# A change to a kernel

A Trainium2 kernel in raw Bass. Each change is traced through the code before it is run; then its result is given, and at the end why.

## The inputs

From the reference program:

~~~python
D_MODEL = 1024
BATCH = 1
SEQ = 512
DEPTH = 2
DEC_BATCH = 1
DEC_SEQ = 256
PAST_LEN = 128
N_META = 16
RMS_EPS = 1e-6
NEG = -1e30
M_HEADS = 4
M_DK = 128
M_DV = 256
M_CHUNK = 64
M_PAD = M_CHUNK - N_META
M_QK_W = M_HEADS * M_DK
M_V_W = M_HEADS * M_DV
M_IN_W = 2 * M_QK_W + 2 * M_V_W + 4 * M_HEADS
D_HEADS = 8
D_HD = 64
D_QK_W = D_HEADS * 2 * D_HD
D_V_W = D_HEADS * 2 * D_HD
D_IN_W = 2 * D_QK_W + D_V_W
ROPE_THETA = 500000.0
ROPE_DIM = D_HD // 4
Q_BLOCK = 128
FF = -(-8 * D_MODEL // (3 * 256)) * 256
N_M_LAYERS = (DEPTH + 1) // 2
N_D_LAYERS = DEPTH // 2
kernel_name = "hybrid_bidir_mlstm_diffattn_encoder"
_drawn_inputs = setup_inputs
def setup_inputs(seed: int = 0) -> dict:
    key = jax.random.key(seed)
    ks = jax.random.split(key, 24)
    f32 = jnp.float32
    def nrm(k, shape, scale):
        return jax.random.normal(k, shape, f32) * scale
    fg_off = jnp.concatenate([jnp.zeros((M_HEADS,), f32), jnp.linspace(3.0, 6.0, M_HEADS, dtype=f32),
                              jnp.zeros((M_HEADS,), f32), jnp.linspace(3.0, 6.0, M_HEADS, dtype=f32)])
    return {
        "x_prompt": nrm(ks[0], (BATCH, SEQ, D_MODEL), 1.0),
        "x_sample": nrm(ks[1], (DEC_BATCH, DEC_SEQ, D_MODEL), 1.0),
        "meta_tokens": nrm(ks[2], (N_META, D_MODEL), 1.0),
        "norm_mix": 1.0 + nrm(ks[3], (DEPTH, D_MODEL), 0.05),
        "norm_ffn": 1.0 + nrm(ks[4], (DEPTH, D_MODEL), 0.05),
        "m_w_in": nrm(ks[5], (N_M_LAYERS, D_MODEL, M_IN_W), D_MODEL ** -0.5),
        "m_b_gate": fg_off[None, :] + nrm(ks[6], (N_M_LAYERS, 4 * M_HEADS), 0.1),
        "m_g_head": 1.0 + nrm(ks[7], (N_M_LAYERS, M_DV), 0.05),
        "m_w_out": nrm(ks[8], (N_M_LAYERS, M_V_W, D_MODEL), M_V_W ** -0.5),
        "d_w_in": nrm(ks[9], (N_D_LAYERS, D_MODEL, D_IN_W), D_MODEL ** -0.5),
        "d_g_q": 1.0 + nrm(ks[10], (N_D_LAYERS, D_HD), 0.05),
        "d_g_k": 1.0 + nrm(ks[11], (N_D_LAYERS, D_HD), 0.05),
        "d_lam_q1": nrm(ks[12], (N_D_LAYERS, D_HD), 0.1),
        "d_lam_k1": nrm(ks[13], (N_D_LAYERS, D_HD), 0.1),
        "d_lam_q2": nrm(ks[14], (N_D_LAYERS, D_HD), 0.1),
        "d_lam_k2": nrm(ks[15], (N_D_LAYERS, D_HD), 0.1),
        "d_g_sub": 1.0 + nrm(ks[16], (N_D_LAYERS, 2 * D_HD), 0.05),
        "d_w_out": nrm(ks[17], (N_D_LAYERS, D_V_W, D_MODEL), D_V_W ** -0.5),
        "ffn_w_in": nrm(ks[18], (DEPTH, D_MODEL, 2 * FF), D_MODEL ** -0.5),
        "ffn_w_out": nrm(ks[19], (DEPTH, FF, D_MODEL), FF ** -0.5),
    }
def setup_inputs(seed=0):
    import zlib
    import numpy as np
    out = dict(_drawn_inputs(seed))
    spreads = {}
    factors = {'d_lam_q2': 200.0, 'd_lam_q1': 2.996}
    for name, (base, spread) in spreads.items():
        noise = np.random.default_rng([zlib.crc32(name.encode()), seed]).standard_normal(out[name].shape)
        drawn = base * np.exp(spread * noise) if base else spread * noise
        out[name] = __import__('jax').numpy.asarray(drawn.astype(out[name].dtype))
    for name, factor in factors.items():
        out[name] = (out[name] * factor).astype(out[name].dtype)
    return out
~~~

## The kernel

This version passes the check below. Parts that the changes do not touch are left out, as marked.

~~~python
import math
from contextlib import ExitStack
import concourse.bass as bass
from concourse import mybir
F32 = mybir.dt.float32
F32R = mybir.dt.float32r
ALU = mybir.AluOpType
ACT = mybir.ActivationFunctionType
AX = mybir.AxisListType
P = 128
D = 1024
KT = D // P
META = 16
LENS = (META + 512, META + 256)
T = sum(LENS)
HT = T // 2
KP = KT // 2
SEGS = ((0, LENS[0] - META, META), (LENS[0] - META, T - 2 * META, LENS[0] + META))
TQ = T - 2 * META
# ... lines 20 to 23 left out
M_HEADS, M_DK, M_DV = 4, 128, 256
D_HEADS, D_HD = 8, 64
# ... lines 26 to 29 left out
TILES = [(s, t0, min(P, LENS[s] - a)) for s in (0, 1) for a in range(0, LENS[s], P)
         for t0 in (sum(LENS[:s]) + a,)]
START = (0, LENS[0])
OF_SEQ = ([0, 1, 2, 3, 4], [5, 6, 7])
SHORT = (4, 7)
HIGH_AGAIN, LOW_ROWS = slice(32, 32 + META), slice(64, 64 + META)
NT = len(TILES)
NQ = TQ // P
Q_SEQ = (0, 0, 0, 0, 1, 1)
# ... lines 39 to 47 left out
XT = 6
X_PAIR = (3, 1)
YL_AT = {OUT0: 2 * M_HEADS, MIX1: 2 * M_HEADS, OUT1: 2 * M_HEADS + D_HEADS, FFN1: 2 * M_HEADS + D_HEADS}
GATE_COLS = 2 * M_HEADS * M_DK + 2 * M_HEADS * M_DV
# ... lines 52 to 58 stand in the diff
BANK_OF = (BANK_R, BANK_Q, BANK_R, BANK_Z, BANK_R, BANK_Q, BANK_R)
OPENS = (0, 1, 3)
WIDTH = (HT, TQ // 2)
# ... lines 62 to 87 left out
ORDER = product_order()
NF = len(ORDER)
PLACE = {job: n for n, job in enumerate(ORDER)}
OUT_ORDER = [(s, j) for s, j in ORDER if s in OUT_OF]
RANK = {job: n for n, job in enumerate(OUT_ORDER)}
N_OUT = len(OUT_ORDER)
# ... lines 94 to 124 left out
MIXN, FFNN, GHEAD, GSUB, GQ, GK, BGATE = 0, 16, 32, 34, 35, 36, 37
NPAR = 38
IDENT, MASKF, ONEHOT, COMP, NCST, NCONST = 0, 128, 256, 260, 262, 390
# ... lines 128 to 145 left out
    for base in (0, D_HD):
# ... lines 147 to 151 left out
class Steps:
    def __init__(self, eng, sem):
        self.eng, self.sem, self.base, self.n = eng, sem, 0, 0
    def __call__(self, ins):
        ins.then_inc(self.sem, 1)
        self.n += 1
    def wait(self):
        self.eng.wait_ge(self.sem, self.base + self.n)
    def loop_start(self, i, per):
        self.entry = self.base + self.n
        self.base = i * per + self.entry
# ... lines 163 to 165 left out
        self.base, self.n = self.entry + count * per, 0
def trunk(nc, x_prompt, x_sample, meta_tokens, norm_mix, norm_ffn, m_w_in, m_b_gate, m_g_head, m_w_out,
# ... lines 168 to 170 left out
    with ctx:
        def sb(name, shape, dt=F32, where=None):
            return (where or ctx).enter_context(nc.sbuf_tensor(name, shape, dt))
        def sem(name):
            return ctx.enter_context(nc.semaphore(name))
# ... lines 176 to 184 left out
        cst = sb("cst", [P, NCST])
# ... lines 186 to 189 left out
        rs = sb("rs", [P, NT])
        epsc = small[:, 0:1]
# ... lines 192 to 196 left out
        ROW = 4 * T
        Y_AT = 23 * ROW
        WK_AT = Y_AT + 2 * KT * ROW
# ... lines 200 to 202 left out
        spare, = place(Y_AT, ("spare", [P, 2, KT, T], F32))
# ... lines 204 to 208 left out
        vh, wt, ce, dd, rd, maskb = place(SPLIT_X, ("vh", [P, NT, M_DV + 2], F32R), ("wt", [P, 5, LENS[0] + P], F32),
                                   ("ce", [P, NT, 4], F32), ("dd", [P, 2, 2], F32), ("rd", [P, 2, 2], F32),
                                          ("maskb", [P, P], F32))
        wtl, = place(SPLIT_X + 4 * NT * (M_DV + 2), ("wtl", [P, 5, LENS[0] + P], F32R))
        vl_parts = [y[:, KT - 2:KT, :].rearrange("p a b -> p (a b)")[:, 0:len(tiles) * (M_DV + 2)]
                    .rearrange("p (i c) -> p i c", i=len(tiles)) for y, tiles in zip((yh, yl), OF_SEQ)]
        h_kept = nc.dram_tensor("h_kept", (P, KP, T), F32, kind="Internal").ap()
        h_first_kept = nc.dram_tensor("h_first_kept", (P, 2, T), F32, kind="Internal").ap()
        maxima_kept = nc.dram_tensor("maxima_kept", (2, M_HEADS, T), F32, kind="Internal").ap()
        mrow, ce_all = place(WK_AT + 9 * ROW, ("mrow", [P, T], F32),
                             ("ce_all", [P, NT, 4, M_HEADS], F32))
        cq, ck, sq, sk, va, at = place(
# ... lines 221 to 227 stand in the diff
        sx = [place(0, (f"sx{layer}", [P, KP * NPROD, 2, WIDTH[layer]], F32R))[0] for layer in range(2)]
        FX_AT = tuple(4 * 2 * NPROD * KP * w for w in WIDTH)
# ... lines 230 to 250 left out
        ps = ctx.enter_context(nc.psum_tensor("ps", [P, 8, 512], F32))
        def pair(p, rows=P):
# ... lines 253 to 286 left out
        def pair_source(layer, b, j):
            first, second = half_of(layer, 0), half_of(layer, 1)
            even, odd = gate_up(layer, 2 * b), gate_up(layer, 2 * b + 1)
# ... lines 290 to 302 left out
        def score_base(j):
            return (j % 2) * 1024 + (512 - LENS[0] // 2 if j in OF_SEQ[0] else 0)
        def tile_of(x, k):
            return x[:, bass.ds(k, 1), :].rearrange("p a b -> p (a b)")
        ident = cst[:, IDENT:IDENT + P]
        cerow = wk[:, 8, :]
        q_sq, k_sq, swapped, v_raw = spare[:, 0, 6, 0:TQ], spare[:, 0, 7, :], spare[:, 1, 6, :], spare[:, 1, 7, :]
# ... lines 310 to 316 stand in the diff
        junk = wkf[:, JUNK:JUNK + P]
        def hn(i):
            at_col = {4: T, 7: T + M_DV}[i] if TILES[i][2] < P else 6 * T + (i - (i > 4)) * M_DV
            return wkf[:, at_col:at_col + M_DV]
        def on(odd, i):
            at_col = ON + (odd * NQ + i) * P
            return wkf[:, at_col:at_col + P]
        def prob(i, c):
            at_col = PROBS + (2 * (i % 2) + c) * LENS[0]
            return wkf[:, at_col:at_col + LENS[0]]
        acc_o = ps[:, 5, P:2 * P]
        TAIL = LENS[0] - 512
        def scores_of(i):
            keys = LENS[Q_SEQ[i]]
            if keys <= 512:
# ... lines 332 to 338 stand in the diff
        x_in = [sem(f"x_in{r}") for r in range(XT)]
        raw_in = [sem("raw_in0"), sem("raw_in1")]
# ... lines 341 to 369 left out
        out_read, hidden_ready = sem("out_read"), sem("hidden_ready")
# ... lines 371 to 375 left out
        maskb_in, attn_zeroed = sem("maskb_in"), sem("attn_zeroed")
        squares_taken = sem("squares_taken")
# ... lines 378 to 389 stand in the diff
        def sum_columns(layer, i, part):
            kind, at = PARTS[part]
# ... lines 392 to 423 left out
        def _(sp):
# ... lines 425 to 477 left out
            sp.dma_start(cst[:, :], consts[:, 0:NCST]).then_inc(consts_in, 16)
            for r in range(XT):
                src = x_prompt[0, r * P:(r + 1) * P, :] if r < 4 else x_sample[0, (r - 4) * P:(r - 3) * P, :]
                sp.dma_start(wkf[:, r * D:(r + 1) * D], src).then_inc(x_in[r], 16)
                if r == 0:
                    sp.dma_start(wkf[0:META, XT * D:(XT + 1) * D], meta_tokens).then_inc(meta_in, 16)
# ... lines 484 to 499 left out
            for hd in range(1, M_HEADS):
                for j in range(6):
                    n = MIX0 + hd * 6 + j
                    if j == 3:
                        sp.wait_ge(maxima_stored, 32)
                        sp.wait_ge(e_ready, hd * NT)
# ... lines 506 to 650 left out
        def _(pe):
# ... lines 652 to 840 left out
            def mlstm_head(hd, n, first=False, last=False):
# ... lines 842 to 854 left out
                def turn_v(c):
# ... lines 856 to 858 left out
                    for i, (_, t0, tz) in enumerate(TILES):
                        at_col = (i if i < 4 else {5: 4, 6: 5, 4: 6, 7: 7}[i]) * M_DV
# ... lines 861 to 864 left out
                def scores(j):
                    s, t0, tz = TILES[j]
# ... lines 867 to 874 left out
                    base, columns = score_base(j), LENS[s] // 2 if s == 0 else LENS[s]
                    for t, (k, q) in enumerate(((high_rows, high_rows), (high_rows, low_rows), (low_rows, high_rows))):
                        for a in range(0, LENS[s], columns):
                            mm = pe.matmul(flat(2)[0:tz, base + a:base + a + columns], k[:, 1, t0:t0 + tz],
                                           q[:, 0, START[s] + a:START[s] + a + columns], start=(t == 0), stop=(t == 2),
                                           skip_group_check=True)
                    mm.then_inc(s_ready, 1)
                def read_state(i):
                    s, t0, tz = TILES[i]
# ... lines 884 to 890 left out
                    for d in range(2):
                        js = [j for j in tiles if (j <= i if d == 0 else j >= i)]
                        for j in js:
                            sz = TILES[j][2]
# ... lines 895 to 899 left out
                            for t, (w, v) in enumerate(passes):
                                mm = pe.matmul(ps[0:tz, state_bank(i) + d, 0:M_DV + 2], w, v,
                                               start=(j == js[0] and t == 0), stop=(j == js[-1] and t == len(passes) - 1),
                                               skip_group_check=True)
# ... lines 904 to 938 left out
            with pe.Fori(0, M_HEADS - 2) as i:
                mlstm_head(i + 1, i * 6 + (MIX0 + 6))
# ... lines 941 to 978 stand in the diff
                else:
                    pe.wait_ge(va_ready, hd * 3 + 1)
                for q, i in enumerate(((0, 1, 2, 3), (5, 6, 4, 7))[part]):
                    _, t0, tz = TILES[i]
                    mm = pe.transpose(turn_bank[0:tz, q * P:(q + 1) * P], v_raw[:, t0:t0 + tz], ident)
                mm.then_inc(va_turned, 1)
            def turn_output(hd, odd, part):
                if part == 0:
                    pe.wait_ge(os_ready, hd + 1)
                else:
                    pe.wait_ge(ol_ready, hd + 1)
                a, b = O_PART[part]
                for i in range(a, b):
                    mm = pe.transpose(turn_bank[:, (i - a) * P:(i - a + 1) * P], on(odd, i), ident)
                mm.then_inc(o_turned, 1)
            def attn_scores(hd, odd, i, first=False):
                s = Q_SEQ[i]
                keys = LENS[s]
                if i == 0:
                    pe.wait_ge(kn_ready, hd + 1)
                if not (first and i == 0):
                    pe.wait_ge(probs_ready, hd * (2 * NQ) + 2 * i)
                both = scores_of(i)
                def component(c, a, b):
                    rows = slice(D_HD * c, D_HD * (c + 1))
                    return pe.matmul(both[:, c, a:b], wk[rows, odd, i * P:(i + 1) * P],
                                     wk[rows, 2 + odd, START[s] + a:START[s] + b], start=True, stop=True)
                if keys > 512:
                    between = ps[:, 1, :].rearrange("p (c k) -> p c k", c=512 // TAIL)[:, 0:512 // TAIL:512 // TAIL - 1, :]
                    pe.matmul(between, wk[:, odd, i * P:(i + 1) * P], kd[:, odd, :], start=True, stop=True,
                              skip_group_check=True)
                    component(0, 0, 512)
                    mm = component(1, TAIL, keys)
                else:
                    component(0, 0, keys)
# ... lines 1014 to 1031 stand in the diff
                                   start=(q == 0), stop=(j == js[-1]), skip_group_check=True)
                mm.then_inc(o_done, 1)
            def head(hd, odd, n, first=False, last=False):
                even = 1 - odd
                def keys_block(k0, k1):
                    if k0 == 0:
                        pe.wait_ge(acc_free, n)
                    run_block(n, even, 3, free=False, k0=k0, k1=k1)
# ... lines 1040 to 1043 left out
                def values_block(k0, k1, **kw):
                    if k0 == 0:
                        pe.wait_ge(acc_free, n + 2)
                    run_block(n + 2, even, 3, free=False, k0=k0, k1=k1, **kw)
                def beside(block, k0, k1, early, **kw):
                    if not last:
                        block(k0, k1, **kw)
                    elif early:
                        q, e0, e1 = early
                        if e0 == 0 and q < 3:
                            pe.wait_ge(acc_free, OUT1 + q)
                        elif e0 == 0:
                            pe.wait_ge(probs_ready, D_HEADS * 2 * NQ)
# ... lines 1057 to 1063 stand in the diff
                    pe.wait_ge(yl_ready, hd + (YL_AT[MIX1] - 1))
                    beside(keys_block, 0, 2, (0, 0, 2))
                turn_values(hd, n if not last else OUT1, 0)
                beside(keys_block, 3 if first else 2, 4, (0, 2, 4))
                turn_values(hd, n, 1)
                beside(keys_block, 4, 5, (0, 4, 5))
                turn_attention(hd, 0, first)
                beside(keys_block, 5, 8, (0, 5, 6))
                attn_scores(hd, odd, 2)
# ... lines 1073 to 1075 left out
                attn_scores(hd, odd, 3)
                attend(hd, odd, 1)
                beside(queries_block, 2, 6, (1, 3, 6))
                turn_attention(hd, 2, first)
                beside(queries_block, 6, 8, None, weave=key_sums(hd + 1, 6, hd * (2 * NQ) + 8))
                attn_scores(hd, odd, 4)
                attend(hd, odd, 2)
                beside(values_block, 0, 2, (2, 0, 3), weave=query_sums(hd + 1, 0))
                turn_attention(hd, 3, first)
# ... lines 1085 to 1106 stand in the diff
            for i, k in enumerate(LAST_ORDER):
                pe.wait_ge(xl_ready, KT + i + 1)
                for q, (w, x) in enumerate(((wh, xh), (wh, xl), (wl, xh))):
                    for half in range(2):
                        mm = pe.matmul(pair(2)[:, half, :], w[:, 0, k * P:(k + 1) * P], x[:, k, half * HT:(half + 1) * HT],
                                       start=(i + q == 0), stop=(i == KT - 1 and q == 2), skip_group_check=True)
                if i == KT - 1:
                    mm.then_inc(block_done, 1)
                    norm_ends(3)
            run_block(MIX1 + 1, 1, 1, tokens="inner")
            pe.wait_ge(norm_root, 3)
# ... lines 1118 to 1127 stand in the diff
                    head(it * 2 + (1 + sub), 1 - sub, it * 6 + (MIX1 + 6 + 3 * sub))
            head(D_HEADS - 1, 1, None, last=True)
            def whole(q, p, k0=0, k1=None):
                run_block(WHOLE1 + q, q, p, (yh, yl), tokens="packed", free=False, k0=k0, k1=k1)
            def rest(q, t, p):
                if t == 0:
                    pe.wait_ge(w_split, REST1 + q + 1)
                for k in range(EARLY_K, KT):
                    col = (4 * q + 2 * (k - EARLY_K) + t) * P
                    for w, x, part in ((wrh, yh, 0), (wrh, yl, 1), (wrl, yh, 2)):
                        for a, b, _ in SEGS:
                            mm = pe.matmul(flat(p)[:, a:b], w[:, col:col + P], x[:, k, a:b],
                                           start=(k == EARLY_K and part == 0), stop=(k == KT - 1 and part == 2),
                                           skip_group_check=True)
# ... lines 1142 to 1168 left out
        def _(ve):
            v = Steps(ve, vstep)
            def evacuate(n, p, dst):
                ve.wait_ge(block_done, n + 1)
                ve.tensor_tensor(two(dst), pair(p), two(rstd[:, :]), ALU.mult).then_inc(acc_free, 1)
            def evacuate_shared(n, p, dst):
                ve.wait_ge(block_done, n + 1)
                ve.tensor_tensor(dst[:, META:T], flat(p)[:, 0:T - META], rstd[:, META:T], ALU.mult)
                ve.tensor_tensor(dst[:, 0:META], flat(p)[:, 512:512 + META], rstd[:, 0:META], ALU.mult).then_inc(acc_free, 1)
            def evacuate_inner(n, p, dst, packed_rstd):
                ve.wait_ge(block_done, n + 1)
                if packed_rstd:
                    ve.tensor_tensor(dst, packed_acc(p), rstd[:, 0:TQ], ALU.mult).then_inc(acc_free, 1)
                else:
                    for a, b, t in SEGS:
                        ins = ve.tensor_tensor(dst[:, a:b], flat(p)[:, a:b], rstd[:, t:t + b - a], ALU.mult)
                    ins.then_inc(acc_free, 1)
            def split_low(src, dst_h, dst_l, ready, done):
                ve.wait_ge(yh_ready, ready)
                ve.tensor_tensor(dst_l, src, dst_h.bitcast(F32), ALU.subtract).then_inc(done, 1)
            def invert(count):
                ve.wait_ge(norm_root, count)
                ve.reciprocal(rstd[:, :], rstd[:, :]).then_inc(rstd_ready, 1)
# ... lines 1192 to 1195 left out
            def add_packed(hm, p):
                (a, b, t), (c, d, u) = SEGS
                v(ve.tensor_tensor(hm[:, a:b], hm[:, t:t + b - a], flat(p)[:, a:b], ALU.add))
                v.wait()
# ... lines 1200 to 1218 left out
            def combinations(layer, at):
# ... lines 1220 to 1225 left out
                def low(j, src):
                    ve.wait_ge(sxh_ready, done + j + 1)
# ... lines 1228 to 1238 left out
                ve.tensor_tensor(n1, xev[:, first], xev[:, second], ALU.subtract).then_inc(tx_ready, 1)
# ... lines 1240 to 1249 left out
                ve.scalar_tensor_tensor(n2, n1, -1.0, xod[:, second], ALU.mult, ALU.subtract).then_inc(tx_ready, 1)
# ... lines 1251 to 1501 left out
            def mlstm_head(hd, n, first=False):
# ... lines 1503 to 1526 left out
                if first:
                    ve.wait_ge(ce_turned, 1)
                    turned = flat(2).rearrange("p (i g c) -> p i g c", i=2 * NT, g=4)
                    for a, b, rows in ((0, 4, P), (5, 7, P), (4, 5, META), (7, 8, META)):
                        ve.tensor_copy(ce_all[0:rows, a:b, :, :], turned[0:rows, a:b, :, 0:M_HEADS]).then_inc(ce_kept, 1)
                    ve.wait_ge(ce_kept, 4)
                else:
                    ve.wait_ge(e_ready, hd * NT)
                    ve.wait_ge(hn_ready, hd * NT)
# ... lines 1536 to 1555 left out
                def state_weights_low(j):
                    s, t0, tz = TILES[j]
                    q, columns = j - OF_SEQ[s][0], LENS[s] + tz
# ... lines 1559 to 1562 left out
                def values_low():
                    def low(a, b, rows, at_col, part, count=1):
                        ve.tensor_tensor(part, flat(2)[0:rows, at_col:at_col + (b - a) * M_DV]
                                         .rearrange("p (i c) -> p i c", i=b - a),
                                         vh[0:rows, a:b, 0:M_DV].bitcast(F32), ALU.subtract).then_inc(vl_ready, count)
# ... lines 1568 to 1575 left out
                def normalise(i):
                    s, t0, tz = TILES[i]
# ... lines 1578 to 1582 left out
                    v.wait()
                    v(ve.tensor_tensor(low, den, low, ALU.max))
                    v.wait()
                    v(ve.reciprocal(rd[0:tz, i % 2, :], dd[0:tz, i % 2, :]))
                    v.wait()
                    v(ve.tensor_scalar(hn(i)[0:tz, :], ps[0:tz, banks, 0:M_DV], rd[0:tz, i % 2, 0:1], None,
                                       ALU.mult))
                    v.wait()
# ... lines 1591 to 1616 left out
                v.wait()
                ve.wait_ge(hn_ready, hd * 8 + 8)
                for i, (_, t0, tz) in enumerate(TILES):
                    ins = ve.tensor_scalar(hn(i)[0:tz, :], hn(i)[0:tz, :], rs[0:tz, i:i + 1], None, ALU.mult)
                ins.then_inc(hs_ready, 1)
# ... lines 1622 to 1634 left out
                v.loop_start(i, M_PER)
                mlstm_head(i + 1, i * 6 + (MIX0 + 6))
            v.loop_end(M_HEADS - 1, M_PER)
# ... lines 1638 to 1644 stand in the diff
                segs, nt = ROPE_SEGS[which], (TQ, T)[which]
                v.wait()
                ve.sem_inc(vector_passed, 1)
                v(ve.stream_shuffle(swapped[:, 0:nt], x, SWAP))
                v.wait()
                for a, b, t in segs:
                    v(ve.tensor_tensor(swapped[:, a:b], swapped[:, a:b], (sq, sk)[which][:, t:t + b - a], ALU.mult))
            def rope_end(which, x, g):
                segs, nt = ROPE_SEGS[which], (TQ, T)[which]
                ve.wait_ge(qsq_ready, g * 2 + (2 - which))
                for a, b, t in segs:
# ... lines 1656 to 1683 stand in the diff
                v.wait()
                ve.scalar_tensor_tensor(nb[:, i, :], mx[:, i, :], -1.0, qkr[:, odd, 2 * i:2 * i + 2],
                                        ALU.mult, ALU.mult).then_inc(nb_ready, 1)
            def combine(hd, i):
                keys = LENS[Q_SEQ[i]]
                ve.wait_ge(probs_ready, hd * (2 * NQ) + (2 * i + 2))
                v(ve.reciprocal(rsum[:, i, :], sums[:, i, :]))
                v.wait()
                v(ve.scalar_tensor_tensor(ratio[:, i:i + 1], sums[:, i, 0:1], lam[:, 7:8], rsum[:, i, 1:2],
                                          ALU.mult, ALU.mult))
                v.wait()
                ve.scalar_tensor_tensor(prob(i, 0)[:, 0:keys], prob(i, 1)[:, 0:keys], ratio[:, i:i + 1],
                                        prob(i, 0)[:, 0:keys], ALU.mult, ALU.add).then_inc(a_ready, 1)
            def output(hd, odd, i):
                ve.wait_ge(o_done, hd * NQ + (i + 1))
                ve.tensor_scalar(on(odd, i), acc_o, rsum[:, i, 0:1], None, ALU.mult).then_inc(o_ready, 1)
            def scale_output(hd, odd):
                ve.wait_ge(oroot, hd + 1)
                v(ve.reciprocal(rs[:, 0:NQ], rs[:, 0:NQ]))
                v.wait()
                ve.wait_ge(o_ready, hd * NQ + NQ)
                for i in range(NQ):
                    ins = ve.tensor_scalar(on(odd, i), on(odd, i), rs[:, i:i + 1], None, ALU.mult)
                ins.then_inc(os_ready, 1)
# ... lines 1708 to 1716 left out
            def head(hd, odd, n, first=False, last=False):
                even = 1 - odd
                qx, kx = wk[:, even, 0:TQ], wk[:, 2 + even, :]
# ... lines 1720 to 1736 left out
                if not last:
                    rope_end(1, kx, hd + 1)
# ... lines 1739 to 1745 left out
                if not last:
                    ve.wait_ge(acc_free, n + 2)
# ... lines 1748 to 1767 stand in the diff
                combine(hd, 5)
                output(hd, odd, 4)
# ... lines 1770 to 1775 left out
            kx, qx = wk[:, 2, :], wk[:, 0, 0:TQ]
            evacuate(MIX1, 2, kx)
            ve.wait_ge(acc_free, MIX1 + 1)
            rope_start(1, kx)
            evacuate_inner(MIX1 + 1, 1, qx, False)
            rope_end(1, kx, 0)
# ... lines 1782 to 1790 stand in the diff
            head(0, 0, MIX1 + 3, first=True)
            with ve.Fori(0, (D_HEADS - 2) // 2) as it:
# ... lines 1793 to 1798 left out
            scale_output(D_HEADS - 1, 1)
# ... lines 1800 to 1805 left out
        def _(sc):
            def high(src, dst, ready, done=yh_ready):
                sc.wait_ge(yt_ready, ready)
                sc.sem_inc(scalar_passed, 1)
                sc.activation(dst, src, ACT.Copy).then_inc(done, 1)
            def root(count):
                sc.wait_ge(norm_sum, count)
                dst, src = (two(rstd[:, :]), pair(3)) if count < 4 else (rstd[:, 0:TQ], packed_acc(3))
                sc.activation(dst, src, ACT.Sqrt, bias=epsc, scale=1.0 / D).then_inc(norm_root, 1)
            def high_part(layer, n):
# ... lines 1816 to 1825 left out
                columns = k_tiles_of(ORDER[n][0]) * P
                sc.activation(slot_of(n, 0)[:, 0:columns], raw_of(n)[:, 0:columns], ACT.Copy).then_inc(prod_hi, 1)
            def product_copy(layer, f, j):
# ... lines 1829 to 1838 left out
                dst = (gate[:, half_of(layer, 0)], up[:, half_of(layer, 1)], gate[:, half_of(layer, 1)])[j]
                sc.activation(dst, product_bank(layer, s, j), ACT.Copy).then_inc(copy_ready, 1)
            def high_of_pair(layer, b, j):
# ... lines 1842 to 1853 left out
                sc.activation(pair_factor(layer, b, j, 0), pair_source(layer, b, j), ACT.Copy).then_inc(pair_high, 1)
            def combinations(layer, at):
                k = PAIR_ORDER[layer][at]
                w = WIDTH[layer]
                first, second = half_of(layer, 0), half_of(layer, 1)
                done = KP * NPROD * layer + NPROD * at
# ... lines 1860 to 1871 left out
                def with_gain(m, dst):
                    tile_complete(m)
                    if layer and at and dst is not xod:
                        if at > 1:
                            sc.wait_ge(sxl_ready, done - NPROD)
                        if at == 1:
                            sc.wait_ge(block_done, REST1 + 2)
                    elif at:
                        sc.wait_ge(sxl_ready, done)
                    gain = par[:, FFNN + KT * layer + m:FFNN + KT * layer + m + 1]
                    sc.activation(dst[:, :], h[:, m, 0:2 * w], ACT.Copy, scale=gain).then_inc(xf_ready, 1)
                def high(j, src):
                    sc.activation(sx[layer][:, k * NPROD + j, 0, :], src, ACT.Copy).then_inc(sxh_ready, 1)
                def square(m, count):
# ... lines 1886 to 1894 left out
                    sc.activation(dst[:, :], h[:, m, 0:2 * w], ACT.Square).then_inc(sq_ready, 1)
# ... lines 1896 to 2070 left out
            sc.activation(rs[:, :], ss[:, :], ACT.Sqrt, bias=epsc, scale=1.0 / D).then_inc(x_rooted, 1)
            sc.wait_ge(norm_sum, 1)
            sc.activation(two(rstd[:, :]), pair(3), ACT.Copy).then_inc(norm_root, 1)
# ... lines 2074 to 2077 left out
            a.wait()
            a(sc.activation(wk[:, 5, :], wk[:, 5, :], ACT.Exp, scale=-1.0))
            a.wait()
            sc.wait_ge(ones_set, 1)
            sc.activation(wk[:, 5, :], wk[:, 5, :], ACT.Ln, bias=ones[:, 0:1]).then_inc(gate_soft, 1)
            def query_key_high(n, x):
                sc.wait_ge(acc_free, n + (x + 1))
                sc.activation(high_rows[:, x, :], wk[:, x, :], ACT.Copy).then_inc(qk_high, 1)
# ... lines 2086 to 2090 left out
            sc.activation(weights_high(SHORT[0], LENS[0] + META), wt[:, SHORT[0], 0:LENS[0] + META], ACT.Copy).then_inc(wth_zero, 1)
            sc.wait_ge(wth_zero, 1)
            sc.wait_ge(gate_m, 1)
            for d in range(2):
                sc.activation(cerow[32 + 64 * d:36 + 64 * d, :], wk[64 * d:64 * d + M_HEADS, 5, :], ACT.Exp,
                              scale=-1.0).then_inc(gate_e, 1)
            def mlstm_head(hd, n, first=False):
# ... lines 2098 to 2100 left out
                else:
                    sc.wait_ge(mrep_done, 1)
                    for d in range(2):
                        sc.activation(two(wk[:, 2 + d, :]), pair(2 + d), ACT.Copy).then_inc(mrep_ready, 1)
                def values():
                    sc.wait_ge(v_turned, hd + 1)
                    for a, b in ((0, 4),) if first else ((0, 2), (2, 4)):
                        sc.activation(vh[:, a:b, 0:M_DV], flat(2)[:, a * M_DV:b * M_DV].rearrange("p (i c) -> p i c", i=b - a),
                                      ACT.Copy).then_inc(vn_ready, (b - a) // 2)
                    sc.activation(vh[:, 5:7, 0:M_DV], flat(2)[:, 4 * M_DV:6 * M_DV].rearrange("p (i c) -> p i c", i=2),
                                  ACT.Copy).then_inc(vn_ready, 1)
                    for rows in (slice(0, META), LOW_ROWS):
                        sc.activation(vh[rows, 4:8:3, 0:M_DV],
                                      flat(2)[0:META, 6 * M_DV:8 * M_DV].rearrange("p (i c) -> p i c", i=2),
                                      ACT.Copy).then_inc(vn_ready, 1)
                def decays(j):
                    s, t0, tz = TILES[j]
# ... lines 2118 to 2120 left out
                    rows = wt[0:tz, q, :]
# ... lines 2122 to 2127 left out
                    for dst, src, d in ops:
                        ins = sc.activation(dst, src, ACT.Exp, bias=ce[0:tz, j, 2 * d:2 * d + 1], scale=-1.0)
                    ins.then_inc(e_ready, 1)
                def state_weights_high(j):
                    s, t0, tz = TILES[j]
                    q, columns = j - OF_SEQ[s][0], LENS[s] + tz
                    sc.wait_ge(wt_ready, hd * 8 + (j + 1))
                    for r in (0, 32) if j in SHORT else (0,):
                        ins = sc.activation(weights_high(q, columns)[r:r + tz, :], wt[0:tz, q, 0:columns], ACT.Copy)
                    ins.then_inc(wth_ready, 1)
                def squares(i):
                    s, t0, tz = TILES[i]
                    sc.wait_ge(hn_ready, hd * 8 + (i + 1))
                    if i:
                        sc.wait_ge(hsq_ready, hd * 8 + i)
                    sc.activation(wkf[0:tz, 0:M_DV], hn(i)[0:tz, :], ACT.Square, accum_out=ss[0:tz, i:i + 1])\
                      .then_inc(hsq_ready, 1)
# ... lines 2145 to 2160 left out
                sc.activation(rs[:, :], ss[:, :], ACT.Sqrt, bias=epsc, scale=1.0 / M_DV).then_inc(hroot, 1)
# ... lines 2162 to 2170 left out
                combinations(0, k)
            ffn(0)
# ... lines 2173 to 2188 stand in the diff
                if part == 0:
                    sc.activation(va[:, odd, 0:4, :], src, ACT.Copy).then_inc(va_ready, 1)
                else:
                    sc.activation(va[:, odd, 5:7, :], src[:, 0:2, :], ACT.Copy).then_inc(va_ready, 1)
                    sc.activation(va[0:META, odd, 4:8:3, :], src[0:META, 2:4, :], ACT.Copy).then_inc(va_ready, 1)
            def exps(hd, odd, i):
                keys = LENS[Q_SEQ[i]]
                for c in range(2):
                    sc.wait_ge(nb_ready, hd * NQ + (i + 1))
                    sc.activation(prob(i, c)[:, 0:keys], scores_of(i)[:, c, :], ACT.Exp, bias=nb[:, i, c:c + 1],
                                  scale=qkr[:, odd, 2 * i + c:2 * i + c + 1], accum_out=sums[:, i, c:c + 1]).then_inc(probs_ready, 1)
            def turned(hd, i):
# ... lines 2201 to 2207 stand in the diff
                    sc.wait_ge(osq_ready, hd * NQ + i)
                sc.activation(junk, on(odd, i), ACT.Square, accum_out=oss[:, odd, i:i + 1]).then_inc(osq_ready, 1)
            def deliver(hd, part):
# ... lines 2211 to 2213 left out
                sc.activation(tile_of(yh, hd)[:, a:b], turn_bank[:, 0:b - a], ACT.Copy, scale=gsub[:, 0:1])\
                  .then_inc((oh_ready, yh_ready)[part], 1)
            def head(hd, odd, n, first=False, last=False):
                even = 1 - odd
# ... lines 2218 to 2234 left out
                turned(hd, 2)
                if not last:
                    squares_of(wk[:, even, 0:TQ], q_sq, n + 2)
                exps(hd, odd, 4)
                squared(hd, odd, 2)
                if not first:
                    output_roots(hd - 1, even)
                if not last:
# ... lines 2243 to 2250 stand in the diff
                    exps(hd + 1, even, 0)
                squared(hd, odd, 4)
                if not first:
# ... lines 2254 to 2260 stand in the diff
            with sc.Fori(0, (D_HEADS - 2) // 2) as it:
                for sub in range(2):
                    head(it * 2 + (1 + sub), 1 - sub, it * 6 + (MIX1 + 6 + 3 * sub))
            head(D_HEADS - 1, 1, None, last=True)
            turned(D_HEADS - 1, 5)
# ... lines 2266 to 2288 left out
    for i, (shape, dtype) in enumerate(_OUTS):
# ... lines 2290 to 2294 left out
~~~

## The check

Each version is built for the chip and then run in the instruction-level simulator with its race detector on. The run must end, and the outputs must be finite and agree with the reference within bounds. A version can fail by a data race, a semaphore race, a deadlock, NaN or inf, wrong values, a read of memory that it has not written, or a refusal by the build. The simulator fills memory that was never written with NaN and refuses most reads of bytes that still belong to an earlier tile.

## Change 1, to the kernel above

~~~diff
--- before.py
+++ after.py
@@ -52,7 +52,7 @@
 M_PER = 41
 ZEROED = 4
 A_PER = 72
-ATTN_SET = 9
+ATTN_SET = 11
 NPROD = 7
 B11, T1, T2, B21, T3, B22, T4 = range(NPROD)
 BANK_R, BANK_Q, BANK_Z = range(3)
@@ -221,7 +221,7 @@
             SPLIT_X, ("cq", [P, LENS[0]], F32), ("ck", [P, LENS[0]], F32), ("sq", [P, LENS[0]], F32),
             ("sk", [P, LENS[0]], F32), ("va", [P, 2, NT, P], F32), ("at", [P, 2, 5, P], F32))
         qk2, qkr, oss, mx, nb, sums, rsum, ratio, lv, lam, gsub, gswap, kd = place(
-            WK_AT + 9 * ROW, ("qk2", [P, 2 * (NQ + NT)], F32), ("qkr", [P, 2, 2 * (NQ + NT)], F32),
+            WK_AT + 9 * ROW, ("qk2", [P, 2 * NQ], F32), ("qkr", [P, 2, 2 * NQ], F32),
             ("oss", [P, 2, NQ], F32), ("mx", [P, NQ, 2], F32), ("nb", [P, NQ, 2], F32), ("sums", [P, NQ, 2], F32),
             ("rsum", [P, NQ, 2], F32), ("ratio", [P, NQ], F32), ("lv", [P, 4, D_HD], F32), ("lam", [P, 8], F32),
             ("gsub", [P, 1], F32), ("gswap", [P, 2], F32), ("kd", [P, 2, 2 * META], F32))
@@ -310,7 +310,6 @@
         x_junk = spare[:, 0, 0:2, :].rearrange("p a b -> p (a b)")[:, 0:D]
         roots_wide = spare[:, 0, 2:4, :].rearrange("p a b -> p (a b)")[:, 0:(NT - 1) * P].rearrange("p (i c) -> p i c", i=NT - 1)
         X_COLUMN = (0, 1, 2, 3, 5, 6, 4)
-        key_roots = spare[:, 0, 6:8, :].rearrange("p a b -> p (a b)")[:, 0:NT * P]
         PROBS = 4 * T
         ON = PROBS + 4 * LENS[0]
         JUNK = ON + 2 * NQ * P
@@ -332,7 +331,9 @@
                 return ps[:, 1:3, 0:keys]
             base = 1024 - TAIL
             return ps[:, 0:4, :].rearrange("p a b -> p (a b)")[:, 0:2 * base].rearrange("p (c k) -> p c k", c=2)[:, :, 0:keys]
-        square_sums = ps[:, 0, 2 * P:2 * P + 2 * (NQ + NT)]
+        square_sums = ps[:, 0, 4 * P - 32:4 * P - 32 + 2 * NQ]
+        blocks = cst[:, MASKF:MASKF + P]
+        K_PART = TILES[4][1]
         turn_bank, second_bank = ps[:, 3, :], ps[:, 2, :]
         O_PART = ((0, 4), (4, NQ))
         consts_in, params_in, meta_in, gate_in = sem("consts_in"), sem("params_in"), sem("meta_in"), sem("gate_in")
@@ -378,12 +379,11 @@
         copy_ready, sum_ready, um_ready, g_ready = sem("copy_ready"), sem("sum_ready"), sem("um_ready"), sem("g_ready")
         xf_ready, tx_ready, sxh_ready, sxl_ready = sem("xf_ready"), sem("tx_ready"), sem("sxh_ready"), sem("sxl_ready")
         qsq_ready, qks_done, qk_root = sem("qsq_ready"), sem("qks_done"), sem("qk_root")
-        lt_ready, lt_turned, kn_ready = sem("lt_ready"), sem("lt_turned"), sem("kn_ready")
+        ks_done, kn_ready, rs_ready = sem("ks_done"), sem("kn_ready"), sem("rs_ready")
         va_turned, va_ready = sem("va_turned"), sem("va_ready")
         sc_ready, nb_ready, probs_ready, a_ready = sem("sc_ready"), sem("nb_ready"), sem("probs_ready"), sem("a_ready")
         a_turned, at_ready, o_done, o_ready, osq_ready, oroot = (sem(n) for n in ("a_turned", "at_ready", "o_done", "o_ready", "osq_ready", "oroot"))
         os_ready, o_turned, oh_ready, ol_ready = sem("os_ready"), sem("o_turned"), sem("oh_ready"), sem("ol_ready")
-        kn_part = sem("kn_part")
         lam_sums, lam_exp, attn_set = sem("lam_sums"), sem("lam_exp"), sem("attn_set")
         out_turned, out_copied = sem("out_turned"), sem("out_copied")
         pool_passed, scalar_passed, vector_passed = sem("pool_passed"), sem("scalar_passed"), sem("vector_passed")
@@ -941,38 +941,27 @@
             mlstm_head(M_HEADS - 1, MIX0 + 6 * (M_HEADS - 1), last=True)
             ffn(0)
             def square_sum(i):
-                if i < NQ:
-                    lhs = q_sq[:, i * P:(i + 1) * P]
-                elif i < NQ + NT - 1:
-                    t0 = TILES[i - NQ][1]
-                    lhs = k_sq[:, t0:t0 + P]
-                else:
-                    lhs = k_sq[:, T - META:T]
-                mm = pe.matmul(square_sums[0:lhs.shape[1], 2 * i:2 * i + 2], lhs, cst[:, COMP:COMP + 2],
+                mm = pe.matmul(square_sums[:, 2 * i:2 * i + 2], q_sq[:, i * P:(i + 1) * P], cst[:, COMP:COMP + 2],
                                start=True, stop=True, skip_group_check=True)
                 if i == NQ - 1:
                     mm.then_inc(qks_done, 1)
             def key_sums(g, k, done=None):
-                def squares():
+                bank = ps[:, 1, :] if done is None else turn_bank
+                def first():
                     pe.wait_ge(qsq_ready, g * 2 + 1)
                     if done is not None:
                         pe.wait_ge(probs_ready, done)
-                keys = [lambda i=i: square_sum(i) for i in range(NQ, NQ + NT)]
-                return {k: [squares] + keys[0:4], k + 1: keys[4:]}
+                    else:
+                        pe.wait_ge(attn_set, ATTN_SET)
+                        pe.wait_ge(out_read, N_OUT)
+                    pe.matmul(bank[:, 0:K_PART], blocks, k_sq[:, 0:K_PART], start=True, stop=True, skip_group_check=True)
+                def second():
+                    pe.matmul(ps[:, 0, 0:T - K_PART], blocks, k_sq[:, K_PART:T], start=True, stop=True,
+                              skip_group_check=True).then_inc(ks_done, 1)
+                return {k: [first], k + 1: [second]}
             def query_sums(g, k):
                 queries = [lambda i=i: square_sum(i) for i in range(NQ)]
                 return {k: [lambda: pe.wait_ge(qsq_ready, g * 2 + 2)] + queries[0:3], k + 1: queries[3:]}
-            def turn_key_roots(g, part, bank=turn_bank):
-                if part == 0:
-                    pe.wait_ge(lt_ready, g + 1)
-                elif bank is turn_bank:
-                    pe.wait_ge(kn_part, g + 1)
-                base = part * TILES[4][1]
-                for i in ((0, 1, 2, 3), (5, 6, 4, 7))[part]:
-                    _, t0, tz = TILES[i]
-                    mm = pe.transpose(bank[:, t0 - base:t0 - base + tz], key_roots[0:tz, i * P:(i + 1) * P],
-                                      ident[0:tz, 0:tz])
-                mm.then_inc(lt_turned, 1)
             def turn_values(hd, n, part):
                 if part == 0:
                     pe.wait_ge(acc_free, n)
@@ -1014,18 +1003,20 @@
                     mm = component(1, 0, keys)
                 mm.then_inc(sc_ready, 1)
             def turn_attention(hd, i, first):
-                if not (first and i == 0):
+                if i < 4 and not (first and i == 0):
                     pe.wait_ge(o_ready, hd * NQ + i)
                 pe.wait_ge(a_ready, hd * NQ + (i + 1))
                 for q, j in enumerate(OF_SEQ[Q_SEQ[i]]):
                     sz = TILES[j][2]
-                    dst = ps[:, 4, q * P:(q + 1) * P] if sz == P else ps[0:sz, 5, 0:P]
+                    dst = ps[0:sz, 4, q * P:(q + 1) * P] if q < 4 else ps[0:sz, 5, 0:P]
                     mm = pe.transpose(dst, prob(i, 0)[:, q * P:q * P + sz], ident)
                 mm.then_inc(a_turned, 1)
             def attend(hd, odd, i):
                 pe.wait_ge(at_ready, hd * NQ + (i + 1))
                 if i == 0:
                     pe.wait_ge(va_ready, hd * 3 + 3)
+                elif i > 3:
+                    pe.wait_ge(o_ready, hd * NQ + i)
                 js = OF_SEQ[Q_SEQ[i]]
                 for q, j in enumerate(js):
                     mm = pe.matmul(acc_o, at[:, i % 2, q, :], va[:, odd, j, :],
@@ -1057,7 +1048,9 @@
                         run_block(OUT1 + q, q % 2, 3 if q < 3 else 0, (yh, yl), EARLY_K, tokens="packed", free=False,
                                   k0=e0, k1=e1)
                 if first:
-                    keys_block(0, 3)
+                    keys_block(0, 1)
+                    attn_scores(0, 0, 0, first=True)
+                    keys_block(1, 3)
                 attn_scores(hd, odd, 1)
                 if not first:
                     attend(hd - 1, even, NQ - 1)
@@ -1085,22 +1078,21 @@
                 attn_scores(hd, odd, 5)
                 beside(values_block, 2, 3, (2, 3, 4))
                 attend(hd, odd, 3)
-                if not last:
-                    turn_key_roots(hd + 1, 0)
-                beside(values_block, 3, 4, (2, 4, 5))
-                if not last:
-                    turn_key_roots(hd + 1, 1)
-                beside(values_block, 4, 5, (2, 5, 6))
+                beside(values_block, 3, 5, (2, 4, 6))
                 turn_attention(hd, 4, first)
-                if not last:
-                    attn_scores(hd + 1, even, 0)
-                if not first:
+                if last:
                     turn_output(hd - 1, even, 0)
                 beside(values_block, 5, 6, (3, 0, 3))
                 attend(hd, odd, 4)
+                if not last:
+                    attn_scores(hd + 1, even, 0)
+                    if not first:
+                        turn_output(hd - 1, even, 0)
+                    values_block(6, 8)
                 if not first:
                     turn_output(hd - 1, even, 1)
-                beside(values_block, 6, 8, (3, 3, 6))
+                if last:
+                    beside(values_block, 6, 8, (3, 3, 6))
                 turn_attention(hd, 5, first)
             pe.wait_ge(w_split, MIX1 + 1)
             pe.wait_ge(out_read, RANK[41, 3] + 1)
@@ -1118,10 +1110,7 @@
             run_block(MIX1 + 2, 0, 3, k1=6, weave={**key_sums(0, 2), **query_sums(0, 4)})
             pe.wait_ge(acc_free, MIX1 + 2)
             run_block(MIX1 + 2, 0, 3, k0=6, k1=7)
-            turn_key_roots(0, 0)
-            turn_key_roots(0, 1, second_bank)
             run_block(MIX1 + 2, 0, 3, k0=7)
-            attn_scores(0, 0, 0, first=True)
             head(0, 0, MIX1 + 3, first=True)
             with pe.Fori(0, (D_HEADS - 2) // 2) as it:
                 for sub in range(2):
@@ -1638,7 +1627,10 @@
             for k in range(KP):
                 combinations(0, k)
             ffn(0)
-            ve.memset(qk2[:, :], 1.0).then_inc(attn_set, 1)
+            ve.memset(blocks, 0.0).then_inc(attn_set, 1)
+            ve.wait_ge(attn_set, ATTN_SET - 2)
+            for rows in (slice(0, D_HD), slice(D_HD, P)):
+                ve.memset(blocks[rows, rows], 1.0).then_inc(attn_set, 1)
             ve.wait_ge(attn_set, ATTN_SET)
             ROPE_SEGS = ([(a, b, META) for a, b, _ in SEGS], [(0, LENS[0], 0), (LENS[0], T, 0)])
             def rope_start(which, x):
@@ -1656,28 +1648,26 @@
                     v(ve.tensor_tensor(x[:, a:b], x[:, a:b], (cq, ck)[which][:, t:t + b - a], ALU.mult))
                 v.wait()
                 v(ve.tensor_tensor(x, x, swapped[:, 0:nt], ALU.add))
-            def invert_key_roots(g, odd):
+            def invert_output_roots(hd):
+                ve.wait_ge(oroot, hd + 1)
+                ve.reciprocal(rs[:, 0:NQ], rs[:, 0:NQ]).then_inc(rs_ready, 1)
+            def invert_key_roots(g, part):
                 ve.wait_ge(qk_root, g + 1)
-                v(ve.reciprocal(qkr[:, odd, 2 * NQ:], qk2[:, 2 * NQ:]))
-                v.wait()
-                ve.tensor_copy(key_roots.rearrange("p (i f) -> p i f", i=2 * NT),
-                               qkr[:, odd, 2 * NQ:].unsqueeze(2).to_broadcast([P, 2 * NT, D_HD])).then_inc(lt_ready, 1)
+                columns = (slice(0, K_PART), slice(K_PART, T))[part]
+                v(ve.reciprocal(k_sq[:, columns], k_sq[:, columns]))
             def invert_query_roots(g, odd):
                 ve.wait_ge(qk_root, g + 1)
-                v(ve.reciprocal(qkr[:, odd, 0:2 * NQ], qk2[:, 0:2 * NQ]))
+                v(ve.reciprocal(qkr[:, odd, :], qk2[:, :]))
                 v.wait()
-                v(ve.tensor_scalar(qkr[:, odd, 0:2 * NQ], qkr[:, odd, 0:2 * NQ], D_HD ** -0.5, None, ALU.mult))
+                v(ve.tensor_scalar(qkr[:, odd, :], qkr[:, odd, :], D_HD ** -0.5, None, ALU.mult))
                 v.wait()
-            def normalise_k(g, odd, x, part, bank=turn_bank):
-                a, b = ((0, TILES[4][1]), (TILES[4][1], T))[part]
-                rows, keys, at_col = ((slice(D_HD, P), slice(0, TAIL), slice(TAIL, 2 * TAIL)),
-                                      (slice(0, D_HD), slice(512, LENS[0]), slice(0, TAIL)))[part]
-                ve.wait_ge(lt_turned, g * 2 + (part + 1))
+            def normalise_k(g, odd, x):
                 v.wait()
-                v(ve.tensor_tensor(kd[rows, odd, at_col], bank[rows, keys.start - a:keys.stop - a], x[rows, keys], ALU.mult))
+                for rows, keys, at_col in ((slice(D_HD, P), slice(0, TAIL), slice(TAIL, 2 * TAIL)),
+                                           (slice(0, D_HD), slice(512, LENS[0]), slice(0, TAIL))):
+                    v(ve.tensor_tensor(kd[rows, odd, at_col], k_sq[rows, keys], x[rows, keys], ALU.mult))
                 v.wait()
-                ve.tensor_tensor(x[:, a:b], bank[:, 0:b - a], x[:, a:b], ALU.mult)\
-                  .then_inc((kn_part, kn_ready)[part], 1)
+                ve.tensor_tensor(x, k_sq, x, ALU.mult).then_inc(kn_ready, 1)
             def maxima(hd, odd, i):
                 ve.wait_ge(sc_ready, hd * NQ + (i + 1))
                 v(ve.tensor_reduce(mx[:, i, :], scores_of(i), AX.X, ALU.max))
@@ -1748,20 +1738,19 @@
                     rope_start(0, qx)
                     rope_end(0, qx, hd + 1)
                 combine(hd, 4)
-                if not last:
-                    invert_key_roots(hd + 1, even)
                 maxima(hd, odd, 5)
                 if not last:
-                    normalise_k(hd + 1, even, kx, 0)
+                    if not first:
+                        invert_output_roots(hd - 1)
+                    invert_key_roots(hd + 1, 0)
                 output(hd, odd, 3)
-                if not last:
-                    invert_query_roots(hd + 1, even)
-                    normalise_k(hd + 1, even, kx, 1)
-                if not first:
+                if last:
                     scale_output(hd - 1, even)
-                if last:
                     add_tile(OUT1 + 2, EARLY[2], 3)
                 else:
+                    invert_key_roots(hd + 1, 1)
+                    normalise_k(hd + 1, even, kx)
+                    invert_query_roots(hd + 1, even)
                     maxima(hd + 1, even, 0)
                 if not first:
                     deliver(hd - 1, 0)
@@ -1782,9 +1771,9 @@
             ve.wait_ge(acc_free, MIX1 + 2)
             rope_start(0, qx)
             rope_end(0, qx, 0)
-            invert_key_roots(0, 0)
-            normalise_k(0, 0, kx, 0)
-            normalise_k(0, 0, kx, 1, second_bank)
+            for part in range(2):
+                invert_key_roots(0, part)
+            normalise_k(0, 0, kx)
             invert_query_roots(0, 0)
             evacuate(MIX1 + 2, 3, v_raw)
             maxima(0, 0, 0)
@@ -2173,16 +2162,21 @@
             def squares_of(x, dst, done):
                 sc.wait_ge(acc_free, done)
                 sc.activation(dst, x, ACT.Square).then_inc(qsq_ready, 1)
-            def key_query_roots(g):
+            def key_query_roots(g, bank=turn_bank):
+                sc.wait_ge(ks_done, g + 1)
+                sc.activation(k_sq[:, 0:K_PART], bank[:, 0:K_PART], ACT.Sqrt, bias=epsc, scale=1.0 / D_HD)
+                sc.activation(k_sq[:, K_PART:T], ps[:, 0, 0:T - K_PART], ACT.Sqrt, bias=epsc, scale=1.0 / D_HD)
                 sc.wait_ge(qks_done, g + 1)
-                end = 2 * (NQ + NT - 1)
-                for rows, a, b in ((P, 0, end), (META, end, end + 2)):
-                    ins = sc.activation(qk2[0:rows, a:b], square_sums[0:rows, a:b], ACT.Sqrt,
-                                        bias=epsc[0:rows, :], scale=1.0 / D_HD)
-                ins.then_inc(qk_root, 1)
+                sc.activation(qk2[:, :], square_sums, ACT.Sqrt, bias=epsc, scale=1.0 / D_HD).then_inc(qk_root, 1)
             def output_roots(hd, odd):
                 sc.wait_ge(osq_ready, hd * NQ + NQ)
                 sc.activation(rs[:, 0:NQ], oss[:, odd, :], ACT.Sqrt, bias=epsc, scale=1.0 / P).then_inc(oroot, 1)
+            def scale_output(hd, odd):
+                sc.wait_ge(rs_ready, hd + 1)
+                sc.wait_ge(o_ready, hd * NQ + NQ)
+                for i in range(NQ):
+                    ins = sc.activation(on(odd, i), on(odd, i), ACT.Copy, scale=rs[:, i:i + 1])
+                ins.then_inc(os_ready, 1)
             def values(g, odd, part):
                 sc.wait_ge(va_turned, g * 2 + (part + 1))
                 src = turn_bank.rearrange("p (i c) -> p i c", i=4)
@@ -2201,7 +2195,8 @@
                 sc.wait_ge(a_turned, hd * NQ + (i + 1))
                 full = len(OF_SEQ[Q_SEQ[i]]) - 1
                 sc.activation(at[:, i % 2, 0:full, :], ps[:, 4, 0:full * P].rearrange("p (q c) -> p q c", q=full), ACT.Copy)
-                sc.activation(at[0:META, i % 2, full, :], ps[0:META, 5, 0:P], ACT.Copy).then_inc(at_ready, 1)
+                short = ps[0:META, 5, 0:P] if full == 4 else ps[0:META, 4, full * P:(full + 1) * P]
+                sc.activation(at[0:META, i % 2, full, :], short, ACT.Copy).then_inc(at_ready, 1)
             def squared(hd, odd, i):
                 sc.wait_ge(o_ready, hd * NQ + (i + 1))
                 if i:
@@ -2243,8 +2238,10 @@
                     key_query_roots(hd + 1)
                 turned(hd, 3)
                 exps(hd, odd, 5)
+                turned(hd, 4)
                 squared(hd, odd, 3)
-                turned(hd, 4)
+                if not first and not last:
+                    scale_output(hd - 1, even)
                 if not first:
                     deliver(hd - 1, 0)
                 if not last:
@@ -2254,7 +2251,7 @@
                     deliver(hd - 1, 1)
             squares_of(wk[:, 2, :], k_sq, MIX1 + 1)
             squares_of(wk[:, 0, 0:TQ], q_sq, MIX1 + 2)
-            key_query_roots(0)
+            key_query_roots(0, ps[:, 1, :])
             exps(0, 0, 0)
             sc.wait_ge(attn_zeroed, 2)
             head(0, 0, MIX1 + 3, first=True)
~~~

### Trace

1. Hunks in order.
 - `ATTN_SET` 9→11.
 - `qk2`, `qkr` shrink to the query columns.
 - `key_roots` is removed.
 - `square_sums` moves to bank 0 columns 480..491; `blocks` aliases `cst[:, MASKF:MASKF+P]`; `K_PART = TILES[4][1]`.
 - Semaphores `lt_ready`, `lt_turned`, `kn_part` go; `ks_done`, `rs_ready` come.
 - PE: `square_sum`, `key_sums` (two block matmuls), no `turn_key_roots`, and changed waits in `turn_attention` and `attend`.
 - PE: `head` is reordered.
 - Vector: block memsets, key-root inversion, `normalise_k` from `k_sq`, `invert_output_roots`, and order changes.
 - Scalar: roots into `k_sq`, `scale_output`, `turned` short tile, `turned(hd,4)` before `squared(hd,3)`.

2. Constants. T = 528+272 = 800, TQ = 768, NQ = 6, NT = 8, K_PART = TILES[4][1] = 512. Part 0 is 512 columns, exactly one bank; part 1 is 288 columns of bank 0 (0..287). `square_sums` is 12 columns at 480..491, disjoint from 0..287. Scores for keys > 512: TAIL = 16, base = 1008, component 0 at flat 0..527, component 1 at 1008..1535. Component 0 thus covers bank 0 and bank 1 columns 0..15; component 1 covers bank 1 496..511 and bank 2. For i = 4, 5 the scores use banks 1 and 2, columns 0..271.

3. `attn_set` count. Removing the qk2 memset and adding three (one `blocks` zero, two ones) gives 9-1+3 = 11. The Vector wait `ATTN_SET - 2` = 9 must be met by the 8 other increments plus the zero memset. Can a later increment meet it in its place? The two ones come after the wait on the same queue, so at most 9 exist before it. 9 therefore requires all, including the zero memset. Count closes exactly.

4. Does `blocks` overwrite a mask still used? `cst` has MASKF at 128..255, ONEHOT at 256, COMP at 260. The mask is used by the mLSTM layer, done before `ffn(0)`; the memset is on Vector after `ffn(0)`. A PE or Pool reader of the mask would lie in mLSTM, whose results feed the ffn that Vector has finished. `maskb` exists separately at SPLIT_X. The readers are unprinted, but the data chain orders them. If unprinted Pool code loaded `maskb` from the mask, it would come before the mLSTM finished. `blocks` dtype is F32, as is `k_sq`; K = 128 rows; out 512 fp32 fits a bank. `blocks` start partitions 0 and 64 are quadrant starts, and memset on 64 partitions is legal.

5. Are the block matmuls right? Output row p = sum over k of blocks[k,p]*k_sq[k,t], the sum over its half. The root is then in place per component. `sqrt(sum/64+eps)`, reciprocal, times x: same normalisation. The scale D_HD**-0.5 remains on the queries. `kd` reads `k_sq[rows, keys]` times x before x is overwritten, with `v.wait()` between. Rows 64..127 keys 0..15 go to column 16..31, rows 0..63 keys 512..527 to column 0..15, as before. `kd` other halves are zeroed elsewhere.

6. First call: `key_sums(0, 2)`, `done=None`, bank = bank 1. It is woven in `run_block(MIX1+2, 0, 3, ...)`, whose accumulator is pair 3, banks 6..7 if pair(p) is 2p, 2p+1. Pair 0 is banks 0, 1, used by which block? MIX1 is evacuated from pair 2 and MIX1+1 from pair 1 (banks 2, 3). Banks 0 and 1 were last read by ffn outputs. The old `square_sums` was in bank 0 as well, and bank 1 was newly taken. The new waits `attn_set` ≥ 11 and `out_read` ≥ N_OUT cover ffn output reads. PE also waits earlier at `out_read, RANK[41, 3]+1`. N_OUT is the total over both layers or one? `OUT_ORDER = [(s, j) for s, j in ORDER if s in OUT_OF]`.

7. Is N_OUT reachable here? ORDER is `product_order()`, and `OUT_OF` lies in left-out lines. `RANK[41, 3] + 1` names stage 41 as late in the first ffn; FFN products with NPROD=7. `BANK_OF` lists seven products and `sx` exists for two layers, so stage numbering may or may not cover both; the definition is not printed. Layer arguments (`copy_ready` with layer, `ORDER[n][0]`, `done = KP*NPROD*layer`) show products for both layers. FF = 2816, 22 tiles with 7 products each... ORDER entries (s, j), j in 0..6, s up to 41 at least. `product_bank(layer, s, j)` takes layer besides s, so s is per layer: one ORDER serves both layers. If `out_read` counted across layers, layer 0 would give exactly N_OUT, which closes the wait. PE has run `ffn(0)` fully, so N_OUT output products were issued and are read by other engines before any PE action is needed. Closed on the printed signature.

8. `first` matmul to bank 1 while `qsq_ready ≥ 1`: Scalar squares k into `k_sq` after `acc_free` MIX1+1. `k_sq` is `spare[:,0,7,:]`, previously used for key_roots too. For the first call `second` writes bank 0 with the same precedents. `attn_scores(0,0,0)` now sits inside `head` after `keys_block(0,1)`; it writes banks 0..2, including bank 2 `pair(1)`, evacuated by `acc_free`. It waits `kn_ready ≥ 1`, which follows qk_root, after Scalar read bank 1 and bank 0 and square_sums. Bank conflict closed. But keys_block(0,1) waits `acc_free, MIX1+3`: Vector does `evacuate(MIX1+2)` before `maxima(0,0,0)`, giving it. No cycle.

9. Is the root read ordered on Scalar? The key root activations carry no increment; the third has `.then_inc(qk_root)`. Scalar is strict FIFO in start, and completion of one engine is in order, so qk_root's completion implies the earlier ones for Vector. The same pattern stood in the old `for ... ins.then_inc` forms and in `scale_output`. Scalar writes `k_sq` after `ks_done`, attached to the second matmul; matmuls complete in program order, so the first one's read of `k_sq` is over.

10. In later heads: `key_sums(hd+1, 6, hd*12+8)` in queries_block 6..8. `first` waits probs_ready ≥ 12hd+8, i.e. exps through tile 3 (4 tiles × 2), after which bank 0 and bank 1 scores are read. `first` uses turn_bank, bank 3. Who reads bank 3? `values` (va), read by Scalar after turn_values, and deliver/`turn_output`. In head hd, turn_values parts 0 and 1 go into bank 3 earlier; Scalar's `values` part 1 must finish first. `attend(hd, odd, 0)` waited `va_ready ≥ 3hd+3`, covering it; that precedes k=6 of the query block. Previous `turn_output(hd-2, ..., 1)` readers: Scalar deliver and Vector deliver (`yl_ready`); turn_values in between waits for `acc_free`, and bank 3 was already rewritten by it. Good. `second` writes bank 0 columns 0..287 while `attn_scores(hd, 4)` and 5 write banks 1, 2. Maxima for 3 read bank 0 before probs. Fine.

11. `query_sums(g, 0)` in values_block: waits qsq_ready 2g+2, then PE writes bank 0 480..491. Meanwhile Scalar `key_query_roots` waits `ks_done` and reads bank 0 0..287, without waiting for `qks_done` first. PE writes into bank 0, the same bank and quadrants, while Scalar reads bank 0? The order: Scalar in head does squares_of(q) which increments qsq_ready 2g+2, then exps(4), squared, output_roots, then key_query_roots. PE query sums are issued when qsq_ready ≥ 2g+2. Nothing forces the bank-0 key root to wait for the query sums: `qks_done` is awaited after it. The PE's `values_block(0,2)` weave at k=0,1 follows `attn_scores(hd, 4)`, `attend(hd, 2)`.

12. Is the overlap possible? Scalar reaches `key_query_roots` after exps(hd,4) and squared(2), which needs o_ready for tile 2: `squared(hd, odd, 2)` waits `o_ready ≥ 6hd+3`, hence attend(2) done. PE after attend(2) immediately runs values_block(0,2) with query sums. Scalar, after squared(2), `output_roots`, reads bank 0. The PE writes could be in flight: values_block(0) also waits `acc_free ≥ n+2` which Vector increments on evacuating queries; whereas Scalar squares_of(q, n+2) waits the same acc_free. So PE's 6 sums lie among the k=0 and k=1 matmuls (one k step is several matmuls), and Vector must produce output(2), Scalar a square and a root; PE reaches k=0, k=1 sums in roughly the same time. Nothing printed orders them. The PSUM rule is by bank × quadrant: the Trainium skill, PSUM page, says TensorE write with ScalarE read on one bank at disjoint columns collides.

13. First call too: `weave={**key_sums(0,2), **query_sums(0,4)}`: k=2 block 0 and k=3 `second` increments ks_done; Scalar waits ks_done ≥ 1 then reads bank 1 and then bank 0 0..287. PE at k=4, 5 writes bank 0 480..491 once `qsq_ready ≥ 2`. Scalar in program order did both squares before key_query_roots, so qsq_ready is 2 before Scalar's read. PE at k=4 matmuls: Scalar's root over bank 1 (512 columns, about 0.6 µs) then bank 0 overlaps with k=4..5. Does any line close this? `qks_done` waits only before `qk2`. In the old code every square sum was complete before the single read. The `mm.then_inc(qks_done)` is at i=5. No other wait. Whether the race detector flags disjoint columns in one bank turns on its granularity; the check lists PSUM bank conflicts among data races.

14. Remaining places. `turn_attention` for i ≥ 4 drops `o_ready`; only tiles j of q < 4 are in bank 4, and bank 5 is not touched (full=2, short at bank 4 columns 256..383). Bank 4 rewrite needs at_ready of i-1, given by attend(i-1). For i=4, at slot 0 was used by attend(2), done before. Attend i>3 waits `o_ready ≥ 6hd+i`, protecting acc_o. In old order attend(hd-1, 5) then turn_attention(hd,0) has o_ready. Good.

15. Scalar `turned(hd,4)` precedes `squared(3)`: no loop. Scalar `scale_output(hd-1)` waits rs_ready ≥ hd-1+1. Vector increments it for hd-1 in each middle head hd=1..6, so values 1..6 match; the last head uses Vector `scale_output`. `rs` reuse: oroot for hd waits osq, in the next head, after Scalar's own reads, which `deliver`'s wait for `o_turned` covers. V steps: A_PER stays 72 for two heads; old counted v in normalise_k 1+1 kd, key reciprocal 1, query 2, scale reciprocal 1 = 6 per head; new: two reciprocals, kd 2, query 2 = 6. Equal.

16. Deadlock around reordered `attn_scores(hd+1, 0)` after attend(4): PE attend(4) waits o_ready 6hd+4 (Vector output(3), before k inversion) fine. PE turn_output part 0 waits os_ready from Scalar, after rs_ready: fine. It writes bank 3 after key roots were read, via kn_ready wait in attn_scores. For the last head bank 3 is free.

17. Ranking: the unordered bank-0 pair of steps 11–13 is the only fault found. It is present in the first call and in each non-last head. Nothing else found hangs or corrupts values. The forecast is a PSUM bank conflict between the query sums and Scalar's root over `ps[:, 0, 0:T - K_PART]`; what remains open is whether the checker counts disjoint columns of one bank.

Verdict before the run: it fails with a data race (chance of passing: 42 in 100).

### Result

The version failed with a data race.

~~~text
PsumBankConflict: PSUM bank conflict (core 0): Activation READ(ps) and the earlier PE WRITE(ps) both use PSUM bank 0, partitions 0-31, and nothing orders them: the earlier instruction is PE instruction #5292 and engine Activation is only synchronized with PE instructions through #5276.
Prior Instruction I-9871 :  PE Matmult out=[dt.float32@ps_set+486:[[4096, 128], [1, 2]]] in=[dt.float32@cst_set+260:[[262, 128], [1, 2]], dt.float32@spare_set+5184:[[12800, 128], [1, 128]]] start_tensor_calc=True stop_tensor_calc=True tile_size=(128, 128) tile_position=(0, 0) 
Current Instruction I-20684 : ACT Activation out=[dt.float32@spare_set+6112:[[12800, 128], [1, 288]]] in=[dt.float32@ps_set:[[4096, 128], [1, 288]], dt.float32@small_set:[[4, 128], [1, 1]], 0.015625, 0] func=ActivationFunctionType.Sqrt 
~~~

## Trying a fix

Steps 11 to 13 found it. PE #5292 writes ps column 486, `square_sum(3)`; Activation is synchronized only through PE #5276 when its Sqrt reads columns 0 to 287 of bank 0. The existing wait on `qks_done` must precede that read.

~~~diff
--- before.py
+++ after.py
@@ -2166,6 +2166,6 @@
                 sc.wait_ge(ks_done, g + 1)
                 sc.activation(k_sq[:, 0:K_PART], bank[:, 0:K_PART], ACT.Sqrt, bias=epsc, scale=1.0 / D_HD)
+                sc.wait_ge(qks_done, g + 1)
                 sc.activation(k_sq[:, K_PART:T], ps[:, 0, 0:T - K_PART], ACT.Sqrt, bias=epsc, scale=1.0 / D_HD)
-                sc.wait_ge(qks_done, g + 1)
                 sc.activation(qk2[:, :], square_sums, ACT.Sqrt, bias=epsc, scale=1.0 / D_HD).then_inc(qk_root, 1)
             def output_roots(hd, odd):
~~~

`qks_done` is incremented by the sixth query sum, so with the wait moved all PE writes to bank 0 precede both Scalar reads of it. The sums wait only for squares that Scalar has already issued, and the moved activation increments nothing, so no new cycle or count arises. The next head's first PE scores wait for `kn_ready`, after the reads. The remaining risk is a second race, in the reordered heads or left-out lines, hidden by this early stop. Chance of passing: 80 in 100.

The patched version passed the check.

The run confirms the cause and the new order: with `qks_done` awaited first, the simulator finds no race and no deadlock; a chip was not tried. The patch cures the fault and adds no more order than needed. It gives up only the overlap of the query sums with the bank 0 root; the root over `bank` still waits for `ks_done` alone. The printed code shows no other place to mend.

## Why change 1 failed

The deciding rule is on the Trainium skill's PSUM page: two engines on one bank and quadrant must be ordered, even at disjoint columns. Before the change, both Sqrt activations over the sums came after the wait for `qks_done`, which the last sum raises. On a chip. If the accesses overlap, it raises `PSUM_COLLISION` and the read may be wrong (not run).

The trace in hindsight. The forecast was right, for the right cause: steps 11 to 13 found the pair, and step 13 the missing order in the first call. Step 13 says that the check lists PSUM bank conflicts among data races; the printed check names only a data race, and it was the result that showed the two to be one class. Its "single read" in the old code was two activations, both after `qks_done`. Step 16 places `output(3)` before the key inversion; the diff puts it after `invert_key_roots(hd + 1, 0)` and before part 1. This closes no cycle, because the PE issues the key and query sums that `qk_root` needs before `attend(hd, odd, 3)`. The result settles the doubt left in step 17: disjoint columns of one bank do count. Step 7 rested on left-out lines (`product_order`, the `out_read` increments), step 6 on a guess about `pair`, and step 4 on unprinted mask readers. The patched version's pass shows no fault there in the simulator.

To carry over. When a change splits one PSUM read into several with separate waits, or packs two results into one bank, check that each read is ordered against every matmul writing that bank and quadrant, not only against those writing its own columns.
